# A change to a kernel

A Trainium2 kernel in raw Bass for eight cores. Each change is traced through the code before it is run; then its result is given, and at the end why.

## The inputs

From the reference program:

~~~python
D_MODEL = 2048
BATCH = 2
SEQ = 4096
DEPTH = 2
DEC_BATCH = 16
DEC_SEQ = 32
PAST_LEN = 1024
CHUNK = 64
N_MIXERS = 2
N_CONV_LAYERS = (DEPTH + N_MIXERS - 1) // N_MIXERS
N_ATTN_LAYERS = DEPTH // N_MIXERS
CONV_K = 31
N_HEADS = 32
N_KV_HEADS = 4
HEAD_DIM = 64
GROUP = N_HEADS // N_KV_HEADS
WINDOW = 128
N_BUCKETS = 32
MAX_DISTANCE = 128
D_FF = 5632
FFN_K = 3
EPS = 1e-6
NEG_INF = -1e30
ATTN_SCALE = HEAD_DIM ** -0.5
def setup_inputs(seed: int = 0) -> dict:
    key = jax.random.key(seed)
    ks = iter(jax.random.split(key, 40))
    D = D_MODEL
    win_cache = min(WINDOW, PAST_LEN)
    def nrm(shape, scale):
        return jax.random.normal(next(ks), shape, jnp.float32) * scale
    return {
        "x_prompt": nrm((BATCH, SEQ, D), 1.0),
        "x_sample": nrm((DEC_BATCH, DEC_SEQ, D), 1.0),
        "c_prompt": nrm((BATCH, D), 1.0),
        "c_sample": nrm((DEC_BATCH, D), 1.0),
        "cache_conv": nrm((N_CONV_LAYERS, DEC_BATCH, CONV_K - 1, D), 0.5),
        "cache_k": nrm((N_ATTN_LAYERS, DEC_BATCH, win_cache, N_KV_HEADS, HEAD_DIM), 1.0),
        "cache_v": nrm((N_ATTN_LAYERS, DEC_BATCH, win_cache, N_KV_HEADS, HEAD_DIM), 1.0),
        "cache_ffn": nrm((DEPTH, DEC_BATCH, FFN_K - 1, D_FF), 1.0),
        "w_mod": nrm((DEPTH, D, 6 * D), 0.5 * D ** -0.5),
        "b_mod": nrm((DEPTH, 6 * D), 0.02),
        "g_norm": 1.0 + nrm((DEPTH, 4, D), 0.05),
        "conv_w_in": nrm((N_CONV_LAYERS, D, 2 * D), D ** -0.5),
        "conv_b_in": nrm((N_CONV_LAYERS, 2 * D), 0.02),
        "conv_w_dw": nrm((N_CONV_LAYERS, CONV_K, D), CONV_K ** -0.5),
        "conv_b_dw": nrm((N_CONV_LAYERS, D), 0.02),
        "conv_ln_g": 1.0 + nrm((N_CONV_LAYERS, D), 0.05),
        "conv_ln_b": nrm((N_CONV_LAYERS, D), 0.02),
        "conv_w_out": nrm((N_CONV_LAYERS, D, D), D ** -0.5),
        "conv_b_out": nrm((N_CONV_LAYERS, D), 0.02),
        "attn_w_q": nrm((N_ATTN_LAYERS, D, N_HEADS * HEAD_DIM), D ** -0.5),
        "attn_w_k": nrm((N_ATTN_LAYERS, D, N_KV_HEADS * HEAD_DIM), D ** -0.5),
        "attn_w_v": nrm((N_ATTN_LAYERS, D, N_KV_HEADS * HEAD_DIM), D ** -0.5),
        "attn_w_o": nrm((N_ATTN_LAYERS, N_HEADS * HEAD_DIM, D), (N_HEADS * HEAD_DIM) ** -0.5),
        "attn_sinks": nrm((N_ATTN_LAYERS, N_HEADS), 0.5),
        "rel_bias": nrm((N_BUCKETS, N_HEADS), 0.3),
        "ffn_w_up": nrm((DEPTH, D, 2 * D_FF), D ** -0.5),
        "ffn_w_dw": nrm((DEPTH, FFN_K, D_FF), FFN_K ** -0.5),
        "ffn_b_dw": nrm((DEPTH, D_FF), 0.02),
        "ffn_w_down": nrm((DEPTH, D_FF, D), D_FF ** -0.5),
    }
~~~

## The kernel

This version passes the check below. Parts that the changes do not touch are left out, as marked.

~~~python
from contextlib import ExitStack
import numpy as np
import concourse.bass as bass
import concourse.mybir as mybir
from concourse.bass_utils import run_bass_kernel_spmd
F32 = mybir.dt.float32
BF16 = mybir.dt.bfloat16
AF = mybir.ActivationFunctionType
ALU = mybir.AluOpType
D = 2048
NCH = 16
DFF = 5632
# ... lines 13 to 25 left out
MODG = {"start": [(0, b, b + 1) for p in range(8) for b in (8 + p, p)], "conv": [(0, 16, 40)], "ffn0": [(0, 40, 48), (1, 0, 40)], "ffn1": [(1, 40, 48)]}
# ... lines 27 to 39 left out
    def up(self, step, by=1):
        self.n += by
        self.at[step] = self.n
        return self.sem, by
# ... lines 44 to 47 left out
def _pv_layout():
    off = {}
    n = 0
    for name, cols in [("gnorm", 8 * 16), ("bmod", 2 * 96), ("cbin", 32), ("cwdw", 512), ("eye", 32), ("cbdw", 16),
# ... lines 52 to 56 left out
PVO, NV = _pv_layout()
# ... lines 58 to 113 left out
class Prog:
# ... lines 115 to 120 left out
    def dram(self):
        nc = self.nc
        I = lambda n, s: nc.dram_tensor(n, s, F32, kind="ExternalInput").ap()
# ... lines 124 to 126 left out
        self.cconv = I("cconv", [128, NCH, 2, 30])
        self.ck = I("ck", [128, 2, 2, 128])
        self.cv = I("cv", [128, 2, 256])
# ... lines 130 to 150 left out
    def alloc(self, ctx):
# ... lines 152 to 157 left out
        self.PV = sb("PV", [128, NV], F32)
# ... lines 159 to 162 left out
        self.SQ = [sb(f"SQ{i}", [128, 480], BF16) for i in range(NSQ)]
# ... lines 164 to 177 left out
        if ph == "in":
            a, b = W0[t]
            o, n = RO[0][t], b - a
        else:
            a, b = STEP[ph][2][t]
            o, n = RO[STEP[ph][0]][t], b - a
        x = self.R[:, o:o + 16 * n].rearrange("p (c t) -> p c t", c=NCH)
        o += 16 * n
        row = [self.R[:, o + k * n:o + (k + 1) * n] for k in range(5 if ph == "in" else 8)]
        if ph == "in":
            return x, [], row[0:4], None, row[4]
        return x, row[0:4], row[4:6] + row[0:2], row[6], row[7]
    def z(self, t):
        a, b = RT[0][t]
        o, n = RO[0][t] + 16 * (b - a), b - a
        return self.Rb[:, 2 * o:2 * o + NCH * n].rearrange("p (c t) -> p c t", c=NCH)
    def conv_mem(self):
        R, Rb = self.R, self.Rb
        o = RO[0][0]
        self.XC, self.WD, self.UB, self.SIG = [], [], [], []
        for i in range(2):
            self.XC.append(Rb[:, 2 * o:2 * o + 4 * XW].rearrange("p (i t) -> p i t", i=4)); o += 2 * XW
        for i in range(2):
            self.WD.append(Rb[:, 2 * o:2 * o + 1024].rearrange("p (g m) -> p g m", m=32)); o += 512
        assert o <= RO[0][0] + 16 * 448
        o = RO[0][1]
        for i in range(2):
# ... lines 205 to 210 stand in the diff
        o = RO[0][2]
        w = T - 30
        self.S1, self.S2, self.MU = [R[:, o + k * w:o + (k + 1) * w] for k in range(3)]; o += 3 * w
        self.A = [R[:, o + k * 450:o + (k + 1) * 450] for k in range(3)]; o += 3 * 450
        self.ONESF = R[:, o:o + 128]; o += 128
        assert o <= RO[0][2] + 16 * 448
    def attn_mem(self):
        R, Rb = self.R, self.Rb
        o = 0
        def f32(n):
            nonlocal o
            v = R[:, o:o + n]
            o += n
            return v
        def b16(n):
            nonlocal o
            v = Rb[:, 2 * o:2 * o + n]
            o += (n + 1) // 2
            return v
        def queries(n):
            return b16(8 * n * 128).rearrange("p (c n q) -> p c n q", c=8, n=n)
        self.Q = [queries(5), queries(6), None]
        self.KSTATE = f32(2 * 128).rearrange("p (k t) -> p k t", k=2)
        self.KSNEW = f32(2 * 2 * 32).rearrange("p (k s t) -> p k s t", k=2, s=2)
        o = 16 * (RT[1][0][1] - RT[1][0][0])
        self.KT = b16(2 * 1280).rearrange("p (k t) -> p k t", k=2)
        self.V = b16(10 * 256).rearrange("p (j f) -> p j f", j=10)
# ... lines 238 to 253 left out
        self.S = [f32(4 * 194).rearrange("p (j c k) -> p j c k", j=2, c=2) for _ in range(4)]
# ... lines 255 to 278 left out
    def signals(self, ctx):
        for n in ("mm",
                  "sq",
                  "ev",
                  "root",
                  "hn",
                  "sg",
                  "zz",
                  "gel",
                  "ex",
                  "rstd",
                  "tn",
                  "res",
                  "modv",
                  "dg",
                  "u",
                  "ln",
                  "gc",
                  "hid",
                  "bt",
                  "kv",
                  "sb",
                  "mx",
                  "den",
                  "pt",
                  "pn",
                  "oo",
                  "d_be", "d_bw", "d_bt", "d_bs",
                  "pl",
                  "wu0", "wu1", "wu2", "wu3", "wu4",
                  "wd0", "wd1", "wd2", "wd3", "wd4", "wd5", "wd6",
                  "d_pv", "d_x0", "d_x1", "d_x2", "d_cf", "d_cc", "d_ak", "d_rs", "d_out",
                  "xc0", "xc1",
                  "xs0", "xs1", "xs2", "xs3"):
            self.sigs[n] = Sig(ctx.enter_context(self.nc.semaphore(n)),
                               None if self.counted is None else self.counted[n])
    def note(self, key):
        return self.notes[key] if self.known is None and key in self.notes else (self.known or {}).get(key, 0)
    def weight_plan(self):
        L = []
        def mods(stage, step=0, steps=1):
            for layer, b in _share(_mod_blocks(stage), step, steps):
                L.append((("mod", layer, b), self.w_mod[layer, b]))
        for p in range(8):
            mods("start", p, 8)
            if p == 0:
                L.append((("in", 0), self.w_in[0]))
# ... lines 326 to 332 stand in the diff
            if layer == 1:
                L.append((("k", 0), self.w_k[0]))
                L.append((("v", 0), self.w_v[0]))
                for b in range(8):
                    L.append((("q", b), self.w_q[b]))
                for b in range(8):
                    L.append((("o", b), self.w_o[b]))
            for j in range(NJ):
                L.append((("up", layer, j), self.w_up[layer, j]))
                if j >= HEAD:
                    mods(("ffn0", "ffn1")[layer], j - HEAD, NJ - HEAD)
            for i in range(NCH):
                for hh in range(2):
                    L.append((("down", layer, i, hh), self.w_down[layer, i, hh]))
        self.plan, self.plan_ix = [], {}
        seen, spans, was = {"u": 0, "d": 0}, [], None
        for k, (name, src) in enumerate(L):
            kind, size, n = ("d", 2816, 7) if name[0] == "down" else ("u", 4096, 5)
            if k == 17:
                seen[kind] = 0
            if was is not None and was != kind:
                seen[kind] = min(range(n), key=lambda s: max(
                    kk for kk in range(k) if spans[kk][0] < (s + 1) * size and spans[kk][1] > s * size))
            if name == ("in", 0):
                i = 4
            elif k < 17:
                i = seen[kind] % 4
# ... lines 360 to 369 left out
    def pvc(self, name, col):
        o = PVO[name] + col
        return self.PV[:, o:o + 1]
    def pe(self, h):
        S, PS = self.sigs, self.PS
        mm, ev = S["mm"], S["ev"]
# ... lines 376 to 401 left out
        def add_squares(ph, kind, t, c, w):
            if c == 0:
                take(("st", ph, kind, t), (S["root"], (kind, ph, t)), STB[t])
            h.wait_ge(*S["sq"]((ph, kind, t, c)))
            q = self.note(("sq", ph, kind, t, c))
            acc(("st", ph, kind, t, c), PS[STB[t]][:, 0:w], [(self.ONES[:, :], self.SQ[q][:, 0:w])], c == 0, c == NCH - 1)
# ... lines 408 to 412 left out
        def mods(stage, step=0, steps=1):
            for layer, b in _share(_mod_blocks(stage), step, steps):
                k, wt = weights(("mod", layer, b))
                at = _mod_blocks(stage).index((layer, b))
                bi = MODB
                if stage == "start":
                    p = at // 2
                    bi = (4, 7)[p % 2]
                    if at % 2 == 0:
                        take(("mod", stage, p), (S["modv"], ("start", p)), bi)
                elif at == 0:
                    take(("mod", stage), (S["modv"], ("evac", stage)), MODB)
                for jj in range(2):
                    o = 3 * (2 * at + jj)
                    acc(("mod", layer, 2 * b + jj), PS[bi][:, o:o + 3],
                        [(wt[:, c, jj * 128:(jj + 1) * 128], self.SCB[:, c, :]) for c in range(NCH)])
                self.notes["last", k] = ("mod", layer, 2 * b + 1)
        def conv(c):
            X, WD = self.XC[c % 2], self.WD[c % 2]
            h.wait_ge(*S["dg"](c))
            h.wait_ge(*S[f"xc{c % 2}"]((c, 15)))
            for n, (a, b) in enumerate(CVT):
                bi = take(("cv", c, n), (ev, ("cv", c, n)))
                for g in range(8):
                    for i in range(4):
                        x = h.matmul(PS[bi][32 * i:32 * i + 32, 0:b - a], lhsT=WD[:, i * 8 + g, :],
                                     rhs=X[:, i, a + 4 * g:b + 4 * g], start=(g == 0), stop=(g == 7))
                x.then_inc(*mm.up(("cv", c, n)))
# ... lines 441 to 510 left out
        def up(layer, j, t):
            a, b = FT[layer][t]
            ph = ("out", "o")[layer]
            k, wt = weights(("up", layer, j))
            np2 = b - a + 2
            bg = take(("g", layer, j, t), (ev, ("g", layer, j, t)))
            acc(("g", layer, j, t), PS[bg][:, 0:np2], [(wt[:, c, 0:128], self.hh(layer, t)[:, c, :]) for c in range(NCH)])
            if j < HEAD and t == 1:
                x_squares(ph, 2, {2: 12, 3: 16}[j])
            bv = take(("v", layer, j, t), (S["hid"], (layer, j, t)))
            acc(("v", layer, j, t), PS[bv][:, 0:b - a],
                [(wt[:, c, 128:256], self.hh(layer, t, a, b)[:, c, :]) for c in range(NCH)])
            if t == 2:
                self.notes["last", k] = ("v", layer, j, t)
        def ffn(layer):
# ... lines 526 to 531 left out
            for j in range(HEAD, NJ):
                for t in range(3):
                    up(layer, j, t)
                mods(("ffn0", "ffn1")[layer], j - HEAD, NJ - HEAD)
# ... lines 536 to 624 left out
        def scores(u):
# ... lines 626 to 629 left out
            if jobs == (17,):
                h.wait_ge(*S["pl"]("ks"))
# ... lines 632 to 664 left out
        def weighted(u):
# ... lines 666 to 668 left out
            if u == 0:
                h.wait_ge(*S["pl"]("vz"))
# ... lines 671 to 707 left out
        h.wait_ge(*S["pl"]("ones"))
# ... lines 709 to 717 left out
                    if p == 0:
                        freed = (S["sg"], (0, t)) if what == "g" else (S["u"], ("u", 0, t) if t < 2 else ("us", 0))
                        take(key, freed)
                    bi = self.notes["bank", key]
                    for kk in (2 * p, 2 * p + 1):
                        x = h.matmul(PS[bi][:, 0:b - a], lhsT=wt[:, kk, o:o + 128], rhs=self.h0(t)[:, kk, :],
                                     start=(kk == 0), stop=(kk == NCH - 1))
                    if p == 7:
                        x.then_inc(*mm.up(key))
            self.notes["last", k] = key
        for t in range(3):
            x_squares("in", t, NCH)
        h.wait_ge(*S["zz"]("scb"))
        use([0, 1, 2, 3, 5, 6])
        for p in range(8):
            mods("start", p, 8)
            if p > 0:
                first_rows(p - 1)
        first_rows(7)
        use([0, 1, 2, 3, 5, 6, 7])
        mods("conv", 0, NCH)
        for c in range(1, NCH):
            k, wt = weights(("in", c))
            for t, (a, b) in enumerate(W0):
                bg = take(("g", c, t), (S["sg"], (c, t)))
                acc(("g", c, t), PS[bg][:, 0:b - a], [(wt[:, kk, 128:256], self.h0(t)[:, kk, :]) for kk in range(NCH)])
# ... lines 744 to 751 stand in the diff
            lo, hi = a - 30, b - 30
            bi = take(("lsum", t), (S["ln"], ("mu", t)))
            h.wait_ge(*S["pl"](("acc", NCH - 2, t)))
            h.wait_ge(*ev(("cv", NCH - 1, t)))
            sq = self.SQ[self.note(("sq", "ln", NCH - 1, t))][:, 0:b - a]
            acc(("lsum", t), PS[bi][:, 0:b - a], [(self.ONESF, self.S1[:, lo:hi]), (self.ONES[:, :], self.z(t)[:, NCH - 1, :])])
            bi = take(("lsq", t), (S["ln"], ("var", t)))
            acc(("lsq", t), PS[bi][:, 0:b - a], [(self.ONESF, self.S2[:, lo:hi]), (self.ONES[:, :], sq)])
        use(range(5))
        proj("out", lambda t, c: self.z(t)[:, c, :], lambda t: S["zz"]((t, NCH - 1)))
        ffn(0)
        attn_proj()
        attention()
        ffn(1)
    def queries(self, b, ii, t, n):
        return self.Q[t][:, (2 * b + ii) % 8, n - (0, 5, 11)[t], :]
    def heads_out(self, b, lo, hi):
        if b < 4:
            return self.O0[:, 2 * b:2 * b + 2, lo - 222:hi - 222]
        t = [n for n in range(3) if RT[1][n][0] <= lo < RT[1][n][1]][0]
        return self.hh(1, t, lo, hi)[:, 2 * b:2 * b + 2, :]
    def act(self, h):
        S, PS = self.sigs, self.PS
        mm, ev, sq = S["mm"], S["ev"], S["sq"]
        ring = {"q": 0, "old": [None] * NSQ}
        done = {}
        def bank(key):
            return PS[self.note(("bank", key))]
        def next_sq(key, taken):
# ... lines 781 to 786 left out
            return self.SQ[q]
        def x_squares(ph, t, n):
            x = self.tile(ph, t)[0]
            w = x.shape[2]
            for c in range(done.get(("x", ph, t), 0), n):
                buf = next_sq((ph, "x", t, c), ("mm", ("st", ph, "x", t, c)))
# ... lines 793 to 798 left out
        def root(ph, kind, t):
            out = self.tile(ph, t)[3 if kind == "p" else 4]
            h.wait_ge(*mm(("st", ph, kind, t, NCH - 1)))
            h.activation(out=out, in_=PS[STB[t]][:, 0:out.shape[1]], func=AF.Sqrt, scale=1.0 / D, bias=EPS
                         ).then_inc(*S["root"].up((kind, ph, t)))
        def norm(ph, t, n):
# ... lines 805 to 811 left out
            TN = self.tile(ph, t)[2]
# ... lines 813 to 828 left out
        def output(ph, i, t, bias):
# ... lines 830 to 839 left out
            buf = next_sq((ph, "p", t, i), ("mm", ("st", ph, "p", t, i)))
# ... lines 841 to 866 left out
        def gate_out(layer, j, t):
            g, gs, _, npc = self.gate(layer, t)
            h.wait_ge(*mm(("g", layer, j, t)))
            if j:
                h.wait_ge(*S["gc"]((layer, j - 1, t)))
                if t == 2:
                    h.wait_ge(*S["pl"](("fst", layer, j - 1)))
# ... lines 874 to 878 left out
        def gelu(layer, j, t):
            cv = self.gate(layer, t)[2]
            h.wait_ge(*S["gc"]((layer, j, t)))
            h.activation(out=cv, in_=cv, func=AF.Gelu_apprx_tanh).then_inc(*S["gel"].up((layer, j, t)))
        def ffn(layer):
# ... lines 884 to 909 left out
            h.wait_ge(*S["pl"](("fst", layer, NJ - 1)))
# ... lines 911 to 926 left out
        def conv_out(c):
            bias = self.pvc("cbdw", c)
            for t, (a, b) in enumerate(CVT):
                z = self.z(t)[:, c, :]
                src = bank(("cv", c, t))
                npc = min(b, TP) - a
                h.wait_ge(*mm(("cv", c, t)))
                if (c, t) == (12, 0):
                    h.wait_ge(*S["d_bw"]("bd"))
                h.activation(out=z[:, 0:npc], in_=src[:, 0:npc], func=AF.Identity, bias=bias)
                buf = next_sq(("ln", c, t), ("pl", ("acc", c, t)) if c < NCH - 1 else ("mm", ("lsq", t)))
                if t == 2:
                    new = src[:, npc:npc + 124].rearrange("p (s t) -> p s t", s=2)[:, :, 30:62]
                    h.activation(out=z[:, npc:npc + 64].rearrange("p (s t) -> p s t", s=2), in_=new, func=AF.Identity, bias=bias)
                    h.activation(out=buf[:, npc:npc + 64].rearrange("p (s t) -> p s t", s=2), in_=new, func=AF.Square, bias=bias)
                h.activation(out=buf[:, 0:npc], in_=src[:, 0:npc], func=AF.Square, bias=bias).then_inc(*ev.up(("cv", c, t)))
        def query(i, t):
# ... lines 944 to 947 left out
            h.wait_ge(*S["pl"](("q0", t)))
            h.activation(out=out[0:64, :, 0:64], in_=src[0:64], func=AF.Copy, scale=0.125)
            h.activation(out=out[64:128, :, 64:128], in_=src[64:128], func=AF.Copy, scale=0.125).then_inc(*ev.up(("q", i, t)))
        def softmax(u):
            _, _, _, jobs = ATTN[u]
            rows, nm, den = self.S[u % 4], self.NM[u % 4], self.DEN[u % 4]
            h.wait_ge(*S["mx"](u))
            for j, n in enumerate(jobs):
                lo = 32 if n == 17 else 0
                for ii in range(2):
                    g = 2 * j + ii
                    x = h.activation(out=rows[:, j, ii, lo:193], in_=rows[:, j, ii, lo:193], func=AF.Exp,
                                     bias=nm[:, g:g + 1], accum_out=den[:, g:g + 1])
            x.then_inc(*S["ex"].up(u))
        h.wait_ge(*S["d_pv"]("pv"))
        cT = self.PV[:, PVO["cT"]:PVO["cT"] + 48].rearrange("p (s c) -> p c s", s=3)
        h.activation(out=self.SCB[:, :, :], in_=cT, func=AF.Silu).then_inc(*S["zz"].up("scb"))
        for t in range(3):
            x_squares("in", t, NCH)
            root("in", "x", t)
        for p in range(8):
            for t in range(3):
                norm("in", t, 2 * p + 2)
        n = 0
        for c in range(NCH):
            for t, (a, b) in enumerate(W0):
                h.wait_ge(*mm(("g", c, t)))
                if n >= 2:
                    pc, pt = divmod(n - 2, 3)
                    h.wait_ge(*S["u"](("u", pc, pt) if pt < 2 else ("us", pc)))
# ... lines 978 to 984 stand in the diff
            h.wait_ge(*mm(("lsum", t)))
            h.activation(out=self.MU[:, a - 30:b - 30], in_=bank(("lsum", t))[:, 0:b - a], func=AF.Copy, scale=1.0 / D
                         ).then_inc(*S["ln"].up(("mu", t)))
        for t, (a, b) in enumerate(RT[0]):
            h.wait_ge(*S["ln"](("var", t)))
            h.activation(out=self.S2[:, a - 30:b - 30], in_=self.S1[:, a - 30:b - 30], func=AF.Sqrt, bias=EPS
                         ).then_inc(*S["root"].up(("ln", t)))
        silu(0, NCH)
        h.wait_ge(*S["d_out"]("ust"))
        proj("out", "cbout")
        ffn(0)
        h.wait_ge(*S["d_rs"](("down0", 0)))
        for t, (a, b) in enumerate(FT[0]):
            if t == 0:
                x_squares("down0", 1, NCH)
                root("down0", "x", 1)
            for kk in range(2):
                h.wait_ge(*mm(("k", kk, t)))
                h.activation(out=self.KT[:, kk, a - KEY0:b - KEY0], in_=bank(("k", kk, t))[:, 0:b - a], func=AF.Copy
                             ).then_inc(*ev.up(("k", kk, t)))
                if t == 1:
                    x_squares("down0", 2, [4, 7][kk])
            for v, j in enumerate(VJ[t]):
                h.wait_ge(*mm(("vt", j)))
                m = 128 if j < 9 else 64
                h.activation(out=self.V[0:m, j, :], in_=bank(("vt", j))[0:m, 0:256], func=AF.Copy).then_inc(*ev.up(("vt", j)))
# ... lines 1011 to 1014 left out
            if t == 2:
                h.wait_ge(*S["d_rs"](("down0", 1)))
# ... lines 1017 to 1028 left out
        h.wait_ge(*S["d_rs"](("down0", 2)))
        for u in range(len(ATTN)):
# ... lines 1031 to 1033 left out
            for n in _between(OFILL, u):
                if n == 0:
                    h.wait_ge(*S["d_out"](("vss1", 1)))
# ... lines 1037 to 1039 left out
    def dve(self, h):
        S, PS = self.sigs, self.PS
        mm, ev = S["mm"], S["ev"]
# ... lines 1043 to 1045 left out
        def rstd(ph, kind, t):
            st = self.tile(ph, t)[3 if kind == "p" else 4]
            h.wait_ge(*S["root"]((kind, ph, t)))
            h.reciprocal(out=st, in_=st).then_inc(*S["rstd"].up((kind, ph, t)))
        def norm(ph, t, n):
            x, _, TN, _, st = self.tile(ph, t)
            for c in range(done.get(("n", ph, t), 0), n):
# ... lines 1053 to 1056 left out
                h.tensor_tensor(out=TN[c % 4], in0=x[:, c, :], in1=st, op=ALU.mult).then_inc(*S["tn"].up((ph, t, c)))
            done["n", ph, t] = max(n, done.get(("n", ph, t), 0))
        def resid(ph, t, n):
            layer, kg, tiles, _ = STEP[ph]
            a, b = tiles[t]
            x, XS, _, st, _ = self.tile(ph, t)
# ... lines 1063 to 1068 left out
            for c in range(first, n + 1):
                if c < n:
                    for (lo, hi, s) in _seq_pieces(a, b):
                        y = h.scalar_tensor_tensor(out=x[:, c, lo - a:hi - a], in0=src[:, c, lo - a:hi - a],
                                                   scalar=self.DER[:, layer, kg, c, s:s + 1], in1=st[:, lo - a:hi - a],
                                                   op0=ALU.mult, op1=ALU.mult)
# ... lines 1075 to 1082 left out
        def derive(layer, which, gidx, kder, is_gate):
            g = self.PV[:, PVO["gnorm"] + (layer * 4 + gidx) * 16: PVO["gnorm"] + (layer * 4 + gidx + 1) * 16]
            gb = g.unsqueeze(2).broadcast_to([128, NCH, 3])
            src = self.MODT[:, layer, which * 16:(which + 1) * 16, :]
            dst = self.DER[:, layer, kder, :, :]
            if is_gate:
                x = h.tensor_tensor(out=dst, in0=src, in1=gb, op=ALU.mult)
            else:
                x = h.scalar_tensor_tensor(out=dst, in0=src, scalar=1.0, in1=gb, op0=ALU.add, op1=ALU.mult)
            x.then_inc(*S["modv"].up(("der", layer, kder)))
        def evac_mod(stage):
            at = 0
            h.wait_ge(*mm(("mod", MODG[stage][-1][0], 2 * MODG[stage][-1][2] - 1)))
            for layer, b0, b1 in MODG[stage]:
                lo, n = 2 * b0, 2 * (b1 - b0)
                o = PVO["bmod"] + layer * 96 + lo
                x = h.tensor_tensor(out=self.MODT[:, layer, lo:lo + n, :],
                                    in0=PS[MODB][:, at * 3:(at + n) * 3].rearrange("p (j s) -> p j s", s=3),
                                    in1=self.PV[:, o:o + n].unsqueeze(2).broadcast_to([128, n, 3]), op=ALU.add)
# ... lines 1102 to 1104 left out
        def gate_conv(layer, j, t):
            g, gs, cv, npc = self.gate(layer, t)
            gc = S["gc"]
            wo = PVO["fwdw"] + layer * 3 * NJ
            wk = [self.PV[:, wo + k * NJ + j: wo + k * NJ + j + 1] for k in range(3)]
            bo = self.PV[:, PVO["fbdw"] + layer * NJ + j: PVO["fbdw"] + layer * NJ + j + 1]
            h.wait_ge(*ev(("g", layer, j, t)))
            if t == 0:
                o = 222 - FT[layer][0][0] + 2
                h.tensor_scalar(out=g[:, o:o + 2], in0=g[:, o:o + 2], scalar1=self.pvc("hm", 0), scalar2=None, op0=ALU.mult
                                ).then_inc(*gc.up((layer, j, "hm")))
                h.wait_ge(*gc((layer, j, "hm")))
            parts = [([g[:, k:k + npc] for k in range(3)], cv[:, 0:npc])]
            if t == 2:
                h.wait_ge(*S["pl"](("pre", layer, j)))
                parts.append(([gs[:, :, k:k + 32] for k in range(3)], cv[:, npc:npc + 64].rearrange("p (s t) -> p s t", s=2)))
            if j:
                h.wait_ge(*S["hid"]((layer, j - 1, t)))
            for src, dst in parts:
                x = h.tensor_scalar(out=dst, in0=src[0], scalar1=wk[0], scalar2=bo, op0=ALU.mult, op1=ALU.add)
            x.then_inc(*gc.up((layer, j, t, 0)))
            h.wait_ge(*gc((layer, j, t, 0)))
            for src, dst in parts:
                x = h.scalar_tensor_tensor(out=dst, in0=src[1], scalar=wk[1], in1=dst, op0=ALU.mult, op1=ALU.add)
            x.then_inc(*gc.up((layer, j, t, 1)))
            h.wait_ge(*gc((layer, j, t, 1)))
            for src, dst in parts:
                x = h.scalar_tensor_tensor(out=dst, in0=src[2], scalar=wk[2], in1=dst, op0=ALU.mult, op1=ALU.add)
            x.then_inc(*gc.up((layer, j, t)))
        def hidden(layer, j, t):
            _, _, cv, _ = self.gate(layer, t)
            w = FT[layer][t][1] - FT[layer][t][0]
            if j == 0:
                h.wait_ge(*S["d_rs"]((("out", "o")[layer], t)))
            h.wait_ge(*S["gel"]((layer, j, t)))
            h.wait_ge(*mm(("v", layer, j, t)))
            h.tensor_tensor(out=self.hid(layer, t, j), in0=cv, in1=bank(("v", layer, j, t))[:, 0:w], op=ALU.mult
# ... lines 1142 to 1176 left out
            evac_mod(("ffn0", "ffn1")[layer])
            if layer == 0:
                derive(0, 5, 3, 3, True)
                derive(1, 1, 0, 0, False)
                derive(1, 2, 1, 1, True)
                derive(1, 4, 2, 2, False)
            else:
                derive(1, 5, 3, 3, True)
        h.wait_ge(*mm("be"))
        h.tensor_copy(out=self.BE[0:32, 0:255], in_=bank("be")[0:32, 0:255]).then_inc(*S["bt"].up("be"))
        h.wait_ge(*S["d_pv"]("pv"))
        for t in range(3):
            rstd("in", "x", t)
        ob = PVO["bmod"]
        for p in range(8):
            h.wait_ge(*mm(("mod", 0, 2 * p + 1)))
            for n, lo in ((2 * p, 16 + 2 * p), (2 * p + 1, 2 * p)):
                x = h.tensor_tensor(out=self.MODT[:, 0, lo:lo + 2, :],
                                    in0=PS[(4, 7)[p % 2]][:, 6 * n:6 * n + 6].rearrange("p (j s) -> p j s", s=3),
                                    in1=self.PV[:, ob + lo:ob + lo + 2].unsqueeze(2).broadcast_to([128, 2, 3]), op=ALU.add)
            x.then_inc(*S["modv"].up(("start", p)))
            h.wait_ge(*S["modv"](("start", p)))
            g = self.PV[:, PVO["gnorm"] + 2 * p:PVO["gnorm"] + 2 * p + 2].unsqueeze(2).broadcast_to([128, 2, 3])
            h.scalar_tensor_tensor(out=self.DER[:, 0, 0, 2 * p:2 * p + 2, :], in0=self.MODT[:, 0, 16 + 2 * p:18 + 2 * p, :], scalar=1.0,
                                   in1=g, op0=ALU.add, op1=ALU.mult).then_inc(*S["modv"].up(("first", p)))
            for t in range(3):
                norm("in", t, 2 * p + 2)
# ... lines 1204 to 1214 stand in the diff
            for t, (a, b) in enumerate(W0):
                src = bank(("a", c, t))
                sig = self.SIG[(c * 3 + t) % 2]
                pb = min(b, TP)
                h.wait_ge(*mm(("a", c, t)))
                h.wait_ge(*S["sg"]((c, t)))
                h.scalar_tensor_tensor(out=U[:, 30 + a:30 + pb], in0=src[:, 0:pb - a], scalar=self.pvc("cbin", c), in1=sig[:, 0:pb - a],
                                       op0=ALU.add, op1=ALU.mult).then_inc(*u.up(("u", c, t)))
                if b > TP:
                    ps3 = src[:, TP - a:T - a].rearrange("p (s t) -> p s t", s=2)
                    sg3 = sig[:, TP - a:T - a].rearrange("p (s t) -> p s t", s=2)
                    h.scalar_tensor_tensor(out=samp[:, :, 30:62], in0=ps3, scalar=self.pvc("cbin", c), in1=sg3, op0=ALU.add, op1=ALU.mult)
                    h.scalar_tensor_tensor(out=self.USTATE[:, c, 0:30], in0=src[:, 1218 - a:TP - a], scalar=self.pvc("cbin", c),
                                           in1=sig[:, 1218 - a:TP - a], op0=ALU.add, op1=ALU.mult)
                    h.scalar_tensor_tensor(out=self.USTATE[:, c, 30:90].rearrange("p (s t) -> p s t", s=2), in0=ps3[:, :, 2:32],
                                           scalar=self.pvc("cbin", c), in1=sg3[:, :, 2:32], op0=ALU.add, op1=ALU.mult
                                           ).then_inc(*u.up(("us", c)))
# ... lines 1232 to 1237 stand in the diff
        ln = S["ln"]
        for t, (a, b) in enumerate(RT[0]):
            mu, var = self.MU[:, a - 30:b - 30], self.S1[:, a - 30:b - 30]
            h.wait_ge(*ln(("mu", t)))
            h.tensor_tensor(out=var, in0=mu, in1=mu, op=ALU.mult).then_inc(*ln.up(("mu2", t)))
            h.wait_ge(*mm(("lsq", t)))
            h.wait_ge(*ln(("mu2", t)))
            h.scalar_tensor_tensor(out=var, in0=bank(("lsq", t))[:, 0:b - a], scalar=1.0 / D, in1=var,
                                   op0=ALU.mult, op1=ALU.subtract).then_inc(*ln.up(("var", t)))
        for t, (a, b) in enumerate(RT[0]):
            w = b - a
            mu, z, rstd_t = self.MU[:, a - 30:b - 30], self.z(t), self.S2[:, a - 30:b - 30]
            h.wait_ge(*S["root"](("ln", t)))
            h.reciprocal(out=rstd_t, in_=rstd_t).then_inc(*ln.up(("r", t)))
            h.wait_ge(*ln(("r", t)))
            for c in range(NCH + 1):
                if c < NCH:
                    n = NCH * t + c
                    if n >= 3:
                        h.wait_ge(*S["zz"](divmod(n - 3, NCH)))
                    h.tensor_tensor(out=self.A[n % 3][:, 0:w], in0=z[:, c, :], in1=mu, op=ALU.subtract).then_inc(*ln.up(("d", t, c)))
                if c > 0:
                    A = self.A[(NCH * t + c - 1) % 3][:, 0:w]
                    h.wait_ge(*ln(("d", t, c - 1)))
                    h.tensor_tensor(out=A, in0=A, in1=rstd_t, op=ALU.mult).then_inc(*ln.up(("y", t, c - 1)))
        ffn(0)
# ... lines 1264 to 1267 left out
        h.tensor_scalar(out=self.KM[0:1, :], in0=self.PV[0:1, PVO["hm"]:PVO["hm"] + 1], scalar1=-1.0, scalar2=30000.0,
                        op0=ALU.add, op1=ALU.mult).then_inc(*bt.up("km"))
        h.wait_ge(*S["hn"](("down0", 1, NCH - 1)))
        h.wait_ge(*S["d_rs"](("down0", 1)))
# ... lines 1272 to 1278 left out
        for i in range(4):
            h.tensor_copy(out=self.ID[32 * i:32 * i + 32, 32 * i:32 * i + 32],
                          in_=self.PV[32 * i:32 * i + 32, PVO["eye"]:PVO["eye"] + 32])
        h.tensor_scalar(out=self.MR[0:1, :, :], in0=self.MR[0:1, :, :], scalar1=self.KM[0:1, 0:1], scalar2=None, op0=ALU.mult
# ... lines 1283 to 1293 left out
        h.wait_ge(*S["d_rs"](("down0", 2)))
# ... lines 1295 to 1323 left out
        def maximum(u):
            m, lo = len(ATTN[u][3]), 32 if ATTN[u][3] == (17,) else 0
            h.wait_ge(*S["sb"]((u, m - 1)))
            h.wait_ge(*S["pl"](("sink", u)))
# ... lines 1328 to 1354 left out
    def pool(self, h):
        S, mm, pl = self.sigs, self.sigs["mm"], self.sigs["pl"]
# ... lines 1357 to 1367 left out
        def mods(stage, step=0, steps=1):
            for layer, b in _share(_mod_blocks(stage), step, steps):
                loads_to(("mod", layer, b))
        def ffn(layer):
            g, gs, _, npc = self.gate(layer, 2)
            for j in range(NJ):
                loads_to(("up", layer, j))
                if j == 0:
                    h.wait_ge(*S["hn"]((("out", "o")[layer], 2, NCH - 1)))
                    h.wait_ge(*S["d_cf"]("cf"))
                else:
                    h.wait_ge(*S["gc"]((layer, j - 1, 2)))
                h.tensor_copy(out=gs[:, :, 0:2], in_=self.CFFN[:, layer, j, :, :]).then_inc(*pl.up(("pre", layer, j)))
                h.wait_ge(*S["ev"](("g", layer, j, 2)))
                if layer == 1 and j == 0:
                    h.wait_ge(*S["d_out"]("fst0"))
                h.tensor_copy(out=self.FST[:, j, 0:2], in_=g[:, npc:npc + 2])
                h.wait_ge(*pl(("pre", layer, j)))
                h.tensor_copy(out=self.FST[:, j, 2:6].rearrange("p (s t) -> p s t", s=2), in_=gs[:, :, 32:34]
                              ).then_inc(*pl.up(("fst", layer, j)))
                if j >= HEAD:
                    mods(("ffn0", "ffn1")[layer], j - HEAD, NJ - HEAD)
            for i in range(NCH):
                for hh in range(2):
                    loads_to(("down", layer, i, hh), 6)
        def sums(c):
            for t, (a, b) in enumerate(RT[0]):
                s1, s2 = self.S1[:, a - 30:b - 30], self.S2[:, a - 30:b - 30]
                h.wait_ge(*S["ev"](("cv", c, t)))
                sq = self.SQ[self.note(("sq", "ln", c, t))][:, 0:b - a]
                if c == 0:
                    h.tensor_copy(out=s1, in_=self.z(t)[:, c, :])
                    h.tensor_copy(out=s2, in_=sq).then_inc(*pl.up(("acc", c, t)))
                else:
                    h.wait_ge(*pl(("acc", c - 1, t)))
                    h.tensor_tensor(out=s1, in0=s1, in1=self.z(t)[:, c, :], op=ALU.add)
                    h.tensor_tensor(out=s2, in0=s2, in1=sq, op=ALU.add).then_inc(*pl.up(("acc", c, t)))
        h.memset(self.ONES[:, :], 1.0).then_inc(*pl.up("ones"))
        h.wait_ge(*S["d_x1"](3))
        mods("start")
        loads_to(("in", 0))
        h.wait_ge(*S["tn"](("in", 2, NCH - 1)))
        h.memset(self.ONESF, 1.0)
# ... lines 1411 to 1425 stand in the diff
        loads_to(("out", 0))
        sums(14)
        for b in range(8):
            loads_to(("out", b))
        ffn(0)
        loads_to(("k", 0))
        for t in range(2):
            h.wait_ge(*S["d_rs"](("down0", t)))
            h.wait_ge(*S["hn"](("down0", t, NCH - 1)))
            if t == 0:
                for q in range(2):
                    h.memset(self.Q[q], 0.0).then_inc(*pl.up(("q0", q)))
        h.memset(self.Q[2], 0.0).then_inc(*pl.up(("q0", 2)))
        h.memset(self.VE, 0.0)
        h.memset(self.VO, 0.0).then_inc(*pl.up("v0"))
        loads_to(("v", 0))
        loads_to(("q", 0))
        h.wait_ge(*S["ev"](("vt", 9)))
        h.wait_ge(*pl("v0"))
        h.tensor_copy(out=self.VE[0:64, :, :], in_=self.V[0:64, :, :]).then_inc(*pl.up("ve"))
        h.wait_ge(*pl("ve"))
        h.tensor_copy(out=self.VO[64:128, :, :], in_=self.V[64:128, 0:9, :]).then_inc(*pl.up("vz"))
        h.wait_ge(*S["d_ak"]("ak"))
        h.wait_ge(*S["d_rs"](("down0", 2)))
        h.wait_ge(*S["hn"](("down0", 2, NCH - 1)))
        h.wait_ge(*pl("vz"))
        h.tensor_copy(out=self.KS[:, :, :, 0:128], in_=self.CK[:, :, :, :])
        h.tensor_copy(out=self.VSC[:, :, :], in_=self.CVI[:, :, :])
        h.tensor_copy(out=self.KS[:, :, :, 128:160], in_=self.KT[:, :, TP - KEY0:T - KEY0].rearrange("p k (s t) -> p k s t", s=2)
                      ).then_inc(*pl.up("ks"))
        def sink(u):
            b = ATTN[u][2]
            return h.tensor_copy(out=self.S[u % 4][:, :, :, 192],
                                 in_=self.PV[:, PVO["sink"] + 2 * b:PVO["sink"] + 2 * b + 2].unsqueeze(1).broadcast_to([128, 2, 2]))
        for u in range(4):
            sink(u).then_inc(*pl.up(("sink", u)))
        for u in range(len(ATTN)):
# ... lines 1463 to 1467 left out
            h.tensor_tensor(out=self.P[u % 3][:, 0:m, :, lo:192], in0=self.S[u % 4][:, 0:m, :, lo:192],
                            in1=self.DEN[u % 4][:, 0:2 * m].rearrange("p (j c) -> p j c", c=2).unsqueeze(3).broadcast_to([128, m, 2, 192 - lo]),
                            op=ALU.mult).then_inc(*S["pn"].up(u))
            if u + 4 < len(ATTN):
                sink(u + 4).then_inc(*pl.up(("sink", u + 4)))
# ... lines 1473 to 1478 left out
    def sp(self, h):
        S, mm = self.sigs, self.sigs["mm"]
        out = S["d_out"]
        def old_rows(ph, t):
# ... lines 1483 to 1485 left out
            XS = self.tile(ph, t)[1]
# ... lines 1487 to 1495 left out
        def step(ph):
            for t, (a, b) in enumerate(STEP[ph][2]):
                if ph == "down0" and t == 2:
                    h.wait_ge(*S["hn"]((ph, 0, NCH - 1)))
                    h.wait_ge(*S["d_rs"]((ph, 0)))
                    key_bias(0)
                old_rows(ph, t)
                h.wait_ge(*S["res"]((ph, t, NCH - 1)))
                h.dma_start(out=self.rs[ph][:, NCH * a:NCH * b].rearrange("p (c t) -> p c t", c=NCH), in_=self.tile(ph, t)[0]
                            ).then_inc(*S["d_rs"].up((ph, t), 16))
        def key_bias(kk):
            h.wait_ge(*S["d_bw"]("bd"))
            for f in range(2):
                src = bass.AP(self.bd.tensor, (16 * f + 8 * kk) * 64 * 256 + 63, [[255, 64], [64 * 256, 8], [1, 192]])
                h.dma_start(out=self.BT[64 * f:64 * f + 64, :, :], in_=src).then_inc(*S["d_bt"].up((kk, f), 16))
        def sample_bias(kk):
            for f in range(2):
                for s in range(2):
                    src = bass.AP(self.bd.tensor, (16 * f + 8 * kk) * 64 * 256 + 63, [[255, 32], [64 * 256, 8], [1, 160]])
                    o = 64 * f + 32 * s
                    h.dma_start(out=self.BS[o:o + 32, :, :], in_=src).then_inc(*S["d_bs"].up((kk, 2 * f + s), 16))
        h.dma_start(out=self.PV[:, :], in_=self.pvec).then_inc(*S["d_pv"].up("pv", 16))
        h.dma_start(out=self.EB[0:32, :], in_=self.ebase).then_inc(*S["d_be"].up("eb", 16))
        h.dma_start(out=self.RB[0:32, :], in_=self.relb).then_inc(*S["d_be"].up("rb", 16))
        for t, (a, b) in enumerate(W0):
            x, w = self.tile("in", t)[0], b - a
            for q in range(4):
                h.dma_start(out=x[:, 4 * q:4 * q + 4, :],
# ... lines 1524 to 1529 stand in the diff
            h.wait_ge(*S["u"](("hm", c)))
            h.wait_ge(*S["pl"](("samp", c)))
            if c >= 2:
                h.wait_ge(*mm(("cv", c - 2, 2)))
            U, X = self.UB[c % 2], self.XC[c % 2]
            for i in range(4):
                for j in range(4):
                    h.dma_start(out=X[32 * j:32 * j + 32, i, :], in_=U[32 * i:32 * i + 32, j:j + XW]
                                ).then_inc(*S[f"xc{c % 2}"].up((c, 4 * i + j), 16))
            if c == 2:
                h.wait_ge(*S["bt"]("be"))
                h.dma_start(out=self.bd[:, :, 0:255], in_=self.BE[0:32, 0:255].unsqueeze(1).broadcast_to([32, 64, 255])
                            ).then_inc(*S["d_bw"].up("bd", 16))
        h.wait_ge(*S["u"](("us", NCH - 1)))
        h.dma_start(out=self.o_ust, in_=self.USTATE[:, :, :]).then_inc(*out.up("ust", 16))
        step("out")
        h.wait_ge(*S["pl"](("fst", 0, NJ - 1)))
        h.dma_start(out=self.o_fst[:, 0, :, :], in_=self.FST[:, :, :]).then_inc(*out.up("fst0", 16))
        step("down0")
        h.wait_ge(*S["hn"](("down0", 1, NCH - 1)))
        h.wait_ge(*S["d_rs"](("down0", 1)))
        sample_bias(0)
        h.wait_ge(*S["hn"](("down0", 2, NCH - 1)))
        h.wait_ge(*S["d_rs"](("down0", 2)))
        h.dma_start(out=self.CK[:, :, :, :], in_=self.ck).then_inc(*S["d_ak"].up("ck", 16))
        h.dma_start(out=self.CVI[:, :, :], in_=self.cv).then_inc(*S["d_ak"].up("ak", 16))
        h.wait_ge(*S["d_ak"]("ak"))
# ... lines 1557 to 1575 left out
        h.wait_ge(*S["pl"](("fst", 1, NJ - 1)))
# ... lines 1577 to 1656 left out
def _prep_core(inp, core):
# ... lines 1658 to 1661 left out
    X = np.zeros((T, D), np.float32)
# ... lines 1663 to 1670 left out
    def put(name, arr):
        arr = np.asarray(arr, np.float32).reshape(128, -1)
        pv[:, PVO[name]:PVO[name] + arr.shape[1]] = arr
# ... lines 1674 to 1678 left out
    put("cwdw", w.reshape(8, 4, NCH, 4, 32).transpose(1, 4, 2, 3, 0))
    put("eye", np.tile(np.eye(32, dtype=np.float32), (4, 1)))
# ... lines 1681 to 1688 left out
    pv[:, PVO["hm"]] = 1.0 if seg > 0 else 0.0
# ... lines 1690 to 1696 left out
    cc = f("cache_conv")[0, 2 * core:2 * core + 2]
    m["cconv"] = np.ascontiguousarray(cc.reshape(2, 30, NCH, 128).transpose(3, 2, 0, 1))
    ck = f("cache_k")[0, 2 * core:2 * core + 2]
    m["ck"] = np.ascontiguousarray(ck.reshape(2, 128, 2, 128).transpose(3, 2, 0, 1))
    cv = f("cache_v")[0, 2 * core:2 * core + 2]
    m["cv"] = np.ascontiguousarray(cv.reshape(2, 128, 256).transpose(1, 0, 2))
# ... lines 1703 to 1754 left out
~~~

## The check

Each version is built for the chip and then run in the instruction-level simulator with its race detector on. The run must end, and the outputs must be finite and agree with the reference within bounds. A version can fail by a data race, a semaphore race, a deadlock, NaN or inf, wrong values, a read of memory that it has not written, or a refusal by the build. The simulator fills memory that was never written with NaN and refuses most reads of bytes that still belong to an earlier tile. The race detector takes semaphore waits and drains, with what follows from them, as order. Queue order serves between TensorE's matmuls and transposes, except in the row-tile case below; on another engine it does not order a compute instruction's write after an earlier compute instruction's read, whatever the distance. It also counts as data races, when nothing orders them, two engines on one PSUM bank and 32-partition quadrant, reads included; two matmuls from different row tiles of one tiling mode into one bank and quadrant; and two Pool instructions in which different Q7 cores both read or both write the same 16 partitions, the cores being counted from each operand's start partition. A wait on an engine's compute instruction covers its earlier compute instructions. Most reads of SBUF or PSUM bytes last written under another tensor's name are refused, padding included.

## Change 1, to the kernel above

~~~diff
--- before.py
+++ after.py
@@ -205,6 +205,7 @@
             self.UB.append(Rb[:, 2 * o:2 * o + UW]); o += UW // 2
         for i in range(2):
             self.SIG.append(R[:, o:o + 512]); o += 512
+        self.CC01 = self.SQ[1][:, 0:240].bitcast(F32).rearrange("p (c s t) -> p c s t", c=2, s=2)
         self.USTATE = R[:, o:o + NCH * 90].rearrange("p (c t) -> p c t", c=NCH); o += NCH * 90
         self.CCONV = R[:, o:o + NCH * 60].rearrange("p (c s t) -> p c s t", c=NCH, s=2); o += NCH * 60
         assert o <= RO[0][1] + 16 * 384
@@ -326,7 +327,10 @@
         for c in range(NCH):
             if c > 0:
                 L.append((("in", c), self.w_in[c]))
-            mods("conv", c, NCH)
+            if c == 2:
+                mods("conv", 1, NCH)
+            if c != 1:
+                mods("conv", c, NCH)
         for b in range(8):
             L.append((("out", b), self.w_out[b]))
         for layer in range(2):
@@ -744,8 +748,12 @@
                 ba = take(("a", c, t), (S["u"], ("u", c, t) if t < 2 else ("us", c)))
                 acc(("a", c, t), PS[ba][:, 0:b - a], [(wt[:, kk, 0:128], self.h0(t)[:, kk, :]) for kk in range(NCH)])
             self.notes["last", k] = ("a", c, t)
-            conv(c - 1)
-            mods("conv", c, NCH)
+            if c == 2:
+                conv(0)
+                mods("conv", 1, NCH)
+            if c >= 2:
+                conv(c - 1)
+                mods("conv", c, NCH)
         conv(NCH - 1)
         use(range(8))
         for t, (a, b) in enumerate(RT[0]):
@@ -978,7 +986,9 @@
                 h.activation(out=self.SIG[n % 2][:, 0:b - a], in_=bank(("g", c, t))[:, 0:b - a], func=AF.Sigmoid,
                              bias=self.pvc("cbin", 16 + c)).then_inc(*S["sg"].up((c, t)))
                 n += 1
-            if c > 0:
+            if c == 2:
+                conv_out(0)
+            if c >= 2:
                 conv_out(c - 1)
         conv_out(NCH - 1)
         for t, (a, b) in enumerate(RT[0]):
@@ -1204,11 +1214,6 @@
         u = S["u"]
         for c in range(NCH):
             if c >= 2:
-                h.wait_ge(*mm(("cv", c - 2, 2)))
-            taps = self.PV[:, PVO["cwdw"] + 32 * c:PVO["cwdw"] + 32 * (c + 1)].unsqueeze(2).broadcast_to([128, 32, 32])
-            eye = self.PV[:, PVO["eye"]:PVO["eye"] + 32].unsqueeze(1).broadcast_to([128, 32, 32])
-            h.tensor_tensor(out=self.WD[c % 2][:, :, :], in0=taps, in1=eye, op=ALU.mult).then_inc(*S["dg"].up(c))
-            if c >= 2:
                 h.wait_ge(*S[f"xc{c % 2}"]((c - 2, 15)))
             U = self.UB[c % 2]
             samp = U[:, 30 + TP:30 + TP + 124].rearrange("p (s t) -> p s t", s=2)
@@ -1232,6 +1237,11 @@
             h.wait_ge(*u(("u", c, 0)))
             h.tensor_scalar(out=U[:, 30 + 194:30 + 224], in0=U[:, 30 + 194:30 + 224], scalar1=self.pvc("hm", 0), scalar2=None,
                             op0=ALU.mult).then_inc(*u.up(("hm", c)))
+            if c >= 2:
+                h.wait_ge(*mm(("cv", c - 2, 2)))
+            taps = self.PV[:, PVO["cwdw"] + 32 * c:PVO["cwdw"] + 32 * (c + 1)].unsqueeze(2).broadcast_to([128, 32, 32])
+            eye = self.PV[:, PVO["eye"]:PVO["eye"] + 32].unsqueeze(1).broadcast_to([128, 32, 32])
+            h.tensor_tensor(out=self.WD[c % 2][:, :, :], in0=taps, in1=eye, op=ALU.mult).then_inc(*S["dg"].up(c))
         evac_mod("conv")
         derive(0, 2, 1, 1, True)
         derive(0, 4, 2, 2, False)
@@ -1411,15 +1421,21 @@
         for i in range(2):
             h.memset(self.UB[i][:, 0:30], 0.0)
             h.memset(self.UB[i][:, UW - 2:UW], 0.0)
-        h.wait_ge(*S["d_cc"]("cc"))
+        h.wait_ge(*S["d_cc"]("c01"))
         for c in range(NCH):
             if c > 0:
                 loads_to(("in", c))
             if c >= 2:
                 h.wait_ge(*S[f"xc{c % 2}"]((c - 2, 15)))
             samp = self.UB[c % 2][:, 30 + TP:30 + TP + 124].rearrange("p (s t) -> p s t", s=2)
-            h.tensor_copy(out=samp[:, :, 0:30], in_=self.CCONV[:, c, :, :]).then_inc(*pl.up(("samp", c)))
-            mods("conv", c, NCH)
+            if c == 2:
+                h.wait_ge(*S["d_cc"]("cc"))
+            past = self.CC01[:, c, :, :] if c < 2 else self.CCONV[:, c, :, :]
+            h.tensor_copy(out=samp[:, :, 0:30], in_=past).then_inc(*pl.up(("samp", c)))
+            if c == 2:
+                mods("conv", 1, NCH)
+            if c != 1:
+                mods("conv", c, NCH)
             if c >= 2:
                 sums(c - 2)
         h.wait_ge(*S["xc1"]((NCH - 1, 15)))
@@ -1524,6 +1540,8 @@
                             in_=self.xin[:, NCH * a + 4 * q * w:NCH * a + 4 * (q + 1) * w].rearrange("p (c t) -> p c t", c=4)
                             ).then_inc(*S[f"d_x{t}"].up(q, 16))
         h.dma_start(out=self.CFFN[:, :, :, :, :], in_=self.cffn).then_inc(*S["d_cf"].up("cf", 16))
+        h.wait_ge(*mm(("st", "in", "x", 2, NCH - 1)))
+        h.dma_start(out=self.CC01, in_=self.cconv[:, 0:2, :, :]).then_inc(*S["d_cc"].up("c01", 16))
         h.wait_ge(*S["tn"](("in", 1, NCH - 1)))
         h.dma_start(out=self.CCONV[:, :, :, :], in_=self.cconv).then_inc(*S["d_cc"].up("cc", 16))
         for c in range(NCH):
~~~

### Trace

1. Hunks in order.
 - `conv_mem`: new view `CC01`, 240 bf16 of `SQ[1]` bitcast to 120 fp32.
 - `weight_plan`: the conv mods of step 1 move behind `("in", 2)`.
 - PE: `conv(0)` and `mods("conv", 1)` move from c=1 to c=2.
 - ACT: `conv_out(0)` moves from c=1 to c=2.
 - DVE: the `WD` build with its `cv(c-2,2)` wait moves from the start of trip c to after `hm`.
 - Pool: waits on `d_cc` step `c01`, copies samples 0 and 1 from `CC01`, waits on `cc` at c=2, and moves the mods.
 - SP: a new DMA into `CC01`, counted on `d_cc` before the existing `cc` DMA.

2. Shape of `CC01`. The 240 bf16 elements are 480 bytes, or 120 fp32, and 2 × 2 × 30 = 120. `SQ` rows are 480 bf16, so the view fits. The source `cconv[:, 0:2, :, :]` is [128, 2, 2, 30] fp32, so no cast is needed. The bytes are written and read through the same `SQ1` tensor, so there is no name change. Pool reads SBUF and writes bf16 `samp`, as the old copy did. This is legal.

3. Does the new DMA overwrite squares still in use? SP executes `h.wait_ge(*mm(("st", "in", "x", 2, NCH - 1)))`. That is the last of the 48 "in" squares to be consumed. PE runs `x_squares("in", t, NCH)` for t = 0, 1, 2, and each `add_squares` waits for ACT's write. Covering PE's earlier matmuls covers all readers of `SQ[1]`, and through them its writers. This closes.

4. Plan order against use.
 - Plan: mods 0, in1, in2, mods 1, mods 2, in3.
 - PE: `mods("conv", 0, NCH)`; at c=1 in1; at c=2 in2, `conv(0)`, mods 1, `conv(1)`, mods 2.
 - Pool: c=0 mods 0; c=1 in1; c=2 in2, mods 1, mods 2.
 The three agree. From c=3 on, all of them run the old sequence.

5. Deadlock through the moved `WD` wait. At c=0, DVE builds `u(0,*)`, `hm(0)`, then `dg(0)`; at c=1 it ends with `dg(1)`. At c=2 it waits for `xc0((0,15))`, which SP supplies after `hm(0)` and `samp(0)`. It then needs `a(2,t)`, which PE issues before `conv(0)`. Only afterwards does it wait for `cv(0,2)`. PE's `conv(0)` needs `dg(0)` and `xc0((0,15))`, and `conv(1)` needs `dg(1)` and `xc1((1,15))`; all come earlier. At c=3 `conv(2)` needs `dg(2)`, which waits only on `cv(0,2)`. At c=15 `dg(15)` waits on `cv(13,2)`, issued at PE's c=14. No cycle is visible.

6. PSUM banks. With seven rotating banks, trip 2 takes six for g/a, three for `conv(0)` and three for `conv(1)`, which comes to twelve. If rotation is in list order, the tenth take reuses the third's bank, `g(2,1)`, freed by `sg(2,1)`; the twelfth reuses the fifth's, `g(2,2)`. ACT issues both before `conv_out(0)`. At c=3 `a(3,0)` needs `ev(cv,0,0)`, already in ACT's order. The body of `take` is left out, but no cycle appears in the printed waits.

7. `WD` hazards. For c ≥ 2 the rewrite still follows `mm(("cv", c - 2, 2))`, which covers the matmuls that read that slot. For c = 0 and 1 it now also follows `u(("u", c, 0))`, a DVE wait that covers the earlier norms, which read tile 0's x. The move adds order here.

8. Can ACT reuse `SQ[1]` before Pool has copied sample 1? `conv_out(0)` takes allocations 48, 49 and 50 of the ring and waits for `cv(0,t)`, which leads back to `samp(0)` only. `conv_out(1)` waits for `cv(1,t)`, then `xc1((1,15))`, then SP's `pl(("samp", 1))`. So slot 1 is safe if `conv_out(1)` or later first reuses it, and exposed if `conv_out(0)` does. `NSQ` and the body of `next_sq` are left out. A ring of five starting at 0 gives slots 3, 4, 0 and then 1, which is safe; a ring of four or eight gives 0, 1, 2, which is a race. This cannot be decided from the printed lines.

9. The `d_cc` counts. SP adds 16 for `c01` (target 16) and 16 for `cc` (target 32). Pool first waits on `S["d_cc"]("c01")`, that is ≥ 16, and then at c=2 on `cc`, ≥ 32. Can increments of `cc` help to meet the first wait?
 Between the two DMAs SP only executes `h.wait_ge(*S["tn"](("in", 1, NCH - 1)))`. That DVE norm depends on weights and modulation, not on `c01` having landed, and SP does not wait on `d_cc`. Pool reaches its `c01` wait only after `tn(("in", 2, NCH - 1))`, which DVE issues after the `tn` step that releases SP. Both DMAs can therefore be in flight when Pool tests for 16.

10. What the count then proves. The Trainium skill's DMA page says that a DMA's sixteen increments come from engines finishing independently, that issue from one engine gives no FIFO completion, and that two in-flight DMAs sharing a semaphore can satisfy the earlier target before the first has landed. It asks for one semaphore per in-flight slot. Here ten increments from `c01` and six from `cc` satisfy ≥ 16. Pool's `tensor_copy` from `CC01` could then read bytes still being written.

11. Could another wait order this? Pool's earlier waits are `d_x1(3)`, weight work and `tn`; none refers to `d_cc`. The old version had one increment on `d_cc`, so its wait was unambiguous. `ck` and `ak` share `d_ak`, but the printed waits name only the last, where the full count is unambiguous. In `step("down0")`, SP waits for tile 0's `d_rs` after issuing tile 1's DMA; whether the left-out part of `old_rows` separates those two is not shown, so it does not settle how the detector counts one queue's DMAs.

12. The `cc` read at c=2 waits for 32, which needs both DMAs complete, and covers `CCONV[:, 2]` to `CCONV[:, 15]`. The last trip copies c=15. This side is sound.

13. Weighing. Shapes, plan order, banks and the moved `WD` build hold. The ring reuse of `SQ[1]` is open. The shared `d_cc` is the fault the printed lines show on every build: an intermediate wait at 16 with a second, unordered 16 behind it. The forecast is a semaphore race at Pool's wait for `c01`. What remains against it is that the detector may treat one queue's DMAs as completing in order.

Verdict before the run: it fails with a semaphore race (chance of passing: 33 in 100).

### Result

The version failed with a semaphore race.

~~~text
SemaphoreRace: Pool (I-37405) waits for semaphore $148 d_cc >= 16, which can be met by SP (I-39043) (incremented it to 16) and also by SP (I-39045) (incremented it to 32): on hardware the wait may pass after either.
~~~

## Trying a fix

Steps 9 and 10 found it: Pool (I-37405) waits for `c01` at 16, while SP's `c01` DMA (I-39043) and `cc` DMA (I-39045) may both be in flight. SP must wait for `c01` before issuing `cc`; that orders the later increments without another semaphore.

~~~diff
--- before.py
+++ after.py
@@ -1544,4 +1544,5 @@
         h.dma_start(out=self.CC01, in_=self.cconv[:, 0:2, :, :]).then_inc(*S["d_cc"].up("c01", 16))
         h.wait_ge(*S["tn"](("in", 1, NCH - 1)))
+        h.wait_ge(*S["d_cc"]("c01"))
         h.dma_start(out=self.CCONV[:, :, :, :], in_=self.cconv).then_inc(*S["d_cc"].up("cc", 16))
         for c in range(NCH):
~~~

The increments from 16 to 32 now follow all sixteen that Pool's wait counts, so only `c01` can meet it. The `c01` DMA depends on no later SP work, so the added wait brings no cycle and no change of count. The main risk is the one of step 8: the omitted ring size may let `conv_out(0)` overwrite `SQ[1]` while Pool copies sample 1. The choice of slot 1 suggests that this was allowed for. Chance of passing: 80 in 100.

The patched version passed the check.

The pass confirms that ordering `cc` after `c01` removes the race; it does not show what `NSQ` is, at which the forecast guessed, and the patched version was not run on a chip. The patch cures the fault. It gives up the overlap of the two `cconv` loads and holds SP's later work until `c01` has landed. Change 1 stays whole. `d_ak` needs no mending at the printed waits, which ask for its full count.

## Why change 1 failed

The deciding rule is on the Trainium skill's DMA page: a DMA's increment of 16 is made up of completions from engines that finish independently, so two DMAs in flight on one semaphore can fill the lower target together. An increment that a wait does not count is safe when it is ordered after that wait, or after the increments that the wait counts. Before the change, `d_cc` had a single DMA, so Pool's wait was for the full count.

A chip could be harmed by the failing version: Pool could copy stale bytes of `SQ[1]` into `samp` as conv state (not run).

The trace in hindsight. The forecast was right. Steps 9 and 10 decided it, and both hold. What steps 1 and 8 and the try call samples 0 and 1 are the channel blocks `c` = 0 and 1: the index into `CC01[:, c, :, :]` is the block, and each copy takes both samples. The result closes step 13's doubt whether one queue's DMAs count as completing in order: here they do not. Step 8 left the reuse of `SQ[1]` open because `NSQ` and `next_sq` are left out; the patched version keeps those lines and passed, so under this check that reuse is no fault. Step 6 assumed list-order bank rotation, with `take` left out; the pass shows no deadlock.

To carry over. When a change adds a second DMA completion to a semaphore, check whether any wait asks for less than the full total while both DMAs may be in flight; if so, give each DMA its own semaphore, make the issuer wait between them, or issue the second only after the lower wait has passed.
